# A change to a kernel

A Trainium2 kernel in Tile for eight cores. Each change is traced through the code before it is run; then its result is given, and at the end why.

## The inputs

From the reference program:

~~~python
D_MODEL = 1024
BATCH = 1
SEQ = 1024
DEPTH = 1
D_PLE = 256
RET_HEAD_DIM = 128
RET_WIDTH = D_MODEL // 2
RET_HEADS = RET_WIDTH // RET_HEAD_DIM
RET_CHUNK = 128
RWKV_HEAD_DIM = 64
RWKV_WIDTH = D_MODEL - RET_WIDTH
RWKV_HEADS = RWKV_WIDTH // RWKV_HEAD_DIM
DECAY_LORA = 64
AAA_LORA = 64
GATE_LORA = 128
D_FF = ((8 * D_MODEL + 3 * 256 - 1) // (3 * 256)) * 256
RET_COLS = 4 * RET_WIDTH
RWKV_COLS = 3 * RWKV_WIDTH + DECAY_LORA + AAA_LORA + GATE_LORA
IN_COLS = RET_COLS + RWKV_COLS
NORM_EPS = 1e-6
RET_GN_EPS = 1e-5
RWKV_GN_EPS = 64e-5
kernel_name = "hybrid_retention_rwkv7_parallel_heads"
_first_inputs = setup_float32
_narrow_inputs = setup_float32
~~~

The reference program's inputs, by name, type and shape, before any split over the cores:

~~~text
x: bfloat16 [1, 1024, 1024]
p: bfloat16 [1, 1, 1024, 256]
norm_mix_w: bfloat16 [1, 1024]
w_in: bfloat16 [1, 1024, 3840]
ret_norm_w: bfloat16 [1, 512]
rw_mu: bfloat16 [1, 1792]
rw_w0: bfloat16 [1, 512]
rw_w2: bfloat16 [1, 64, 512]
rw_a0: bfloat16 [1, 512]
rw_a2: bfloat16 [1, 64, 512]
rw_g2: bfloat16 [1, 128, 512]
rw_k_k: bfloat16 [1, 512]
rw_k_a: bfloat16 [1, 512]
rw_r_k: bfloat16 [1, 8, 64]
rw_ln_w: bfloat16 [1, 512]
rw_ln_b: bfloat16 [1, 512]
w_o: bfloat16 [1, 1024, 1024]
norm_ffn_w: bfloat16 [1, 1024]
w_gate: bfloat16 [1, 1024, 2816]
w_up: bfloat16 [1, 1024, 2816]
w_down: bfloat16 [1, 2816, 1024]
norm_ple_w: bfloat16 [1, 1024]
w_ple_gate: bfloat16 [1, 1024, 1024]
w_ple_up: bfloat16 [1, 256, 1024]
final_norm_w: bfloat16 [1024]
~~~

## The kernel

This version passes the check below. Parts that the changes do not touch are left out, as marked.

~~~python
from contextlib import ExitStack
import numpy as np
import ml_dtypes
import concourse.bass as bass
from concourse import mybir
BF = mybir.dt.bfloat16
F32 = mybir.dt.float32
ALU = mybir.AluOpType
ACT = mybir.ActivationFunctionType
ALL8 = ("core_a", "core_b", "hbm")
GROUPS = [list(range(8))]
LC = 0.5 * float(np.exp(-0.5))
# ... lines 13 to 26 left out
def _constants():
    bf = ml_dtypes.bfloat16
    i = np.arange(128)
    ident = np.eye(128, dtype=np.float32)
    rot = np.zeros((128, 128), np.float32)
# ... lines 32 to 46 left out
    ph = np.repeat(ang.astype(np.float32), 2)[:, None].astype(np.float64) * pos[None, :]
    trig = np.concatenate([np.cos(ph), np.sin(ph)], axis=1).astype(bf)
    lg = np.log(1.0 - 2.0 ** (-5.0 - np.arange(4)))
    rmask = np.stack([le * np.exp(-l * (i[:, None] + 1.0)) for l in lg]).astype(bf)
    rcol = np.stack(
# ... lines 52 to 54 left out
def kernel(tc, ins, outs):
    nc = tc.nc
    out = outs[0]
    V, S, G, PE, SP = nc.vector, nc.scalar, nc.gpsimd, nc.tensor, nc.sync
    pid = nc.partition_id()
    pack_np, trig_np, rmask_np, rcol_np = _constants()
    pack_d = nc.inline_tensor(pack_np, name="c_pack")
    trig_d = nc.inline_tensor(trig_np, name="c_trig")
    rmask_d = nc.inline_tensor(rmask_np, name="c_rmask")
    rcol_d = nc.inline_tensor(rcol_np, name="c_rcol")
    def mm(o, l, r, start=True, stop=True, skip=False):
        return PE.matmul(o, lhsT=l, rhs=r, start=start, stop=stop, skip_group_check=skip)
    chain = []
    def wdma(o, i, window=2):
        ins_ = SP.dma_start(out=o, in_=i)
        if len(chain) >= window:
            tc.add_manual_dep(
                ins_.ins,
                chain[-window].ins.name,
                mybir.DependencyInfo(mybir.DependencyClass.Sync, mybir.DependencyReason.DATA),
                reason="prefetch window",
            )
        chain.append(ins_)
        return ins_
    wpool = tc.sbuf_pool(name="weights", bufs=1, side="right")
    pool = tc.sbuf_pool(name="keep", bufs=1)
    with wpool as wp, pool as kp, ExitStack() as wu_stack:
        wg = wp.tile([128, 8, 2816], BF, name="wg")
# ... lines 83 to 89 stand in the diff
        gsb = kp.tile([128, 512], BF, name="gsb")
        ones = kp.tile([128, 128], BF, name="ones")
        mhalf = kp.tile([128, 8], F32, name="mhalf")
        eps = kp.tile([128, 2], F32, name="eps")
        fnw = kp.tile([128, 1024], BF, name="fnw")
        ident = pack[:, 0:128]
        rotm = pack[:, 128:256]
        lt = pack[:, 256:384]
        le = pack[:, 384:512]
        gt = pack[:, 512:640]
        sel1 = pack[:, 640:704]
# ... lines 101 to 111 stand in the diff
            w5 = pm.tile([128, 8, 256], BF, name="w5")
            w4 = pm.tile([128, 8, 128], BF, name="w4")
            w3 = pm.tile([128, 8, 128], BF, name="w3")
            wq = pm.tile([128, 8, 128], BF, name="wq")
            wk = pm.tile([128, 8, 128], BF, name="wk")
            wgate = p1.tile([128, 8, 512], BF, name="wgate")
            trig = pm.tile([128, 2048], BF, name="trig")
            rmask = p1.tile([128, 128], BF, name="rmask")
            rcol = p1.tile([128, 3], F32, name="rcol")
            wa2 = p1.tile([128, 64], BF, name="wa2")
            g2 = p1.tile([128, 512], BF, name="g2")
            po = p1.tile([128, 256], BF, name="po")
            wpu = p1.tile([128, 2, 1024], BF, name="wpu")
            lnw = p1.tile([128, 64], BF, name="lnw")
# ... lines 126 to 155 stand in the diff
            wdma(wgate[:], win[:, :, 1536:2048])
            wdma(g2[:], ins["rw_g2"][0])
            wdma(po[:], ins["p"][0, 0])
            wdma(wpu[:], ins["w_ple_up"][0].rearrange("(k p) f -> p k f", p=128))
            wor = ins["w_o"][0].rearrange("(k p) f -> p k f", p=128)
            for k in range(0, 8, 2):
                wdma(wo[:, k : k + 2], wor[:, k : k + 2])
            wgr = ins["w_gate"][0].rearrange("(k p) f -> p k f", p=128)
            wur = ins["w_up"][0].rearrange("(k p) f -> p k f", p=128)
            def wload(dst, src):
                for f0 in range(0, 2816, 512):
                    fn = min(512, 2816 - f0)
                    for k in range(0, 8, 4):
# ... lines 169 to 192 stand in the diff
                xnO = p1.tile([128, 8, 128], BF, name="xnO")
                V.tensor_tensor(
                    xnO[:], pt[:].rearrange("p (k t) -> p k t", k=8), vecf[:, 16:24].unsqueeze(2).broadcast_to([128, 8, 128]), op=ALU.mult
                )
                xnA = pm.tile([128, 9, 8, 128], BF, name="xnA")
                V.memset(xnA[:, 0, :, :], 0.0)
# ... lines 199 to 206 stand in the diff
                V.tensor_scalar(om[:, 6:7], vecf[:, 6:7], -1.0, None, op0=ALU.mult)
                V.tensor_scalar(om[:, 7:8], vecf[:, 7:8], 0.5, None, op0=ALU.mult)
# ... lines 209 to 216 stand in the diff
                                w[:, k, c0:c1],
                                xnA[:, 1 + 4 * h : 5 + 4 * h, k, :],
                                start=(k == 0),
# ... lines 220 to 232 stand in the diff
                for s in range(2):
                    P = slice(64 * s, 64 * s + 64)
                    t4 = p1.tile([128, 512], F32, name=f"t4{s}", tag="f", bufs=4)
                    hh = p1.tile([128, 512], BF, name=f"rk{s}")
                    for h in range(2):
                        H = slice(64 * h, 64 * h + 64)
                        S.activation(t4[H, :], ps4[P, h * 512 : (h + 1) * 512], ACT.Copy, scale=om[P, 0:1])
                    V.tensor_copy(hh[0:64, 0:1], t4[0:64, 0:1])
                    V.scalar_tensor_tensor(hh[0:64, 1:512], ps4[P, 0:511], vecf[P, 0:1], t4[0:64, 1:512], op0=ALU.mult, op1=ALU.add)
                    V.scalar_tensor_tensor(hh[64:128, :], ps4[P, 511:1023], vecf[P, 0:1], t4[64:128, :], op0=ALU.mult, op1=ALU.add)
                    rk.append(hh)
                r_, k_ = rk
                psz = one("psz")
                psa = one("psa")
                for h in range(2):
# ... lines 248 to 253 stand in the diff
                S.activation(ta[:], psa[:], ACT.Tanh, scale=0.5, bias=om[:, 5:6])
                onesf = p1.tile([128, 1], F32, name="onesf")
                V.memset(onesf[:], 1.0)
                gcum = p1.tile([128, 512], F32, name="gcum", tag="f", bufs=4)
                V.tensor_tensor_scan(gcum[:], thz[:], onesf[:].broadcast_to([128, 512]), 0.0, op0=ALU.add, op1=ALU.add)
                gv = gcum[:].rearrange("p (j t) -> p j t", j=4)
                cmid = p1.tile([128, 5], F32, name="cmid")
                V.tensor_copy(cmid[:, 0:4].unsqueeze(2), gv[:, :, 63:64])
                gc = p1.tile([128, 512], F32, name="gc", tag="f", bufs=4)
                V.tensor_tensor(gc[:].rearrange("p (j t) -> p j t", j=4), gv, cmid[:, 0:4].unsqueeze(2).broadcast_to([128, 4, 128]), op=ALU.subtract)
                ngp = p1.tile([128, 512], F32, name="ngp", tag="f", bufs=4)
                V.scalar_tensor_tensor(ngp[:], thz[:], 1.0, gc[:], op0=ALU.add, op1=ALU.subtract)
                Gp = p1.tile([128, 512], BF, name="Gp")
                Gi = p1.tile([128, 512], BF, name="Gi")
                Gf = p1.tile([128, 512], BF, name="Gf")
                S.activation(Gp[:], ngp[:], ACT.Exp, scale=LC)
                S.activation(Gi[:], gc[:], ACT.Exp, scale=LC)
                S.activation(Gf[:], gc[:], ACT.Exp, scale=-LC)
                ph = p1.tile([64, 12], F32, name="ph")
                V.tensor_tensor(ph[0:64, 0:3], cmid[0:64, 1:4], cmid[0:64, 0:3], op=ALU.subtract)
                V.tensor_tensor(ph[0:64, 8:9], gcum[0:64, 511:512], cmid[0:64, 3:4], op=ALU.subtract)
                V.tensor_copy(ph[0:64, 9:10], cmid[64:128, 0:1])
                V.tensor_tensor(ph[0:64, 3:4], ph[0:64, 8:9], ph[0:64, 9:10], op=ALU.add)
                V.tensor_tensor(ph[0:64, 4:7], cmid[64:128, 1:4], cmid[64:128, 0:3], op=ALU.subtract)
                S.activation(ph[0:64, 0:7], ph[0:64, 0:7], ACT.Exp, scale=-LC)
                def wt(n):
                    return p1.tile([128, 512], BF, name=n)
                kn, sq, at, am, bt, m_, kt, rt, rkk = (wt(n) for n in ("kn", "sq", "at", "am", "bt", "m_", "kt", "rt", "rkk"))
                bb, k2 = am, m_
                V.tensor_scalar(kn[:], k_[:], om[:, 6:7], None, op0=ALU.mult)
                V.tensor_scalar(am[:], ta[:], -0.5, -0.5, op0=ALU.mult, op1=ALU.add)
                V.tensor_scalar(m_[:], ta[:], om[:, 7:8], om[:, 8:9], op0=ALU.mult, op1=ALU.add)
# ... lines 286 to 288 left out
                V.tensor_tensor(at[:], kn[:], Gp[:], op=ALU.mult)
                V.tensor_tensor(bt[:], bb[:], Gi[:], op=ALU.mult)
# ... lines 291 to 298 stand in the diff
                S.copy(vT[0:64, :], ps3[0:64, :])
                V.tensor_copy(vT[64:128, 0:1], t3[64:128, 0:1])
                V.scalar_tensor_tensor(
                    vT[64:128, 1:1024], ps3[64:128, 0:1023], vecf[64:128, 2:3], t3[64:128, 1:1024], op0=ALU.mult, op1=ALU.add
                )
                pv = one("pv", BF, 1024)
                for c in range(8):
# ... lines 306 to 311 stand in the diff
                    mm(pn[:, 8 + 2 * j : 10 + 2 * j], rkk[:, j * 128 : (j + 1) * 128], rkw[:])
                n2 = p1.tile([128, 2, 4], F32, name="n2")
                sb = p1.tile([128, 2, 4], F32, name="sb")
                V.tensor_scalar(n2[:], pn[:, 0:8].rearrange("p (j h) -> p h j", h=2), 1e-24, None, op0=ALU.max)
                V.reciprocal(n2[:], n2[:])
                V.tensor_copy(sb[:], pn[:, 8:16].rearrange("p (j h) -> p h j", h=2))
                btok = p1.tile([128, 4, 128], BF, name="btok")
                ktok = p1.tile([128, 4, 128], BF, name="ktok")
                Wa = [p1.tile([128, 4, 128], BF, name=f"Wa{g}") for g in range(2)]
                for nm, src in (("a", at), ("b", bt), ("k", kt)):
                    ptt = one("pt" + nm, BF, 512)
# ... lines 323 to 332 left out
                X, XT, ARB, ARK = [], [], [], []
                for g in range(2):
# ... lines 335 to 358 left out
                    S.copy(xt0[:].rearrange("p j t -> p (j t)"), pxt[:])
                    psq = one(f"psq{g}", F32, 256)
                    for j in range(4):
                        mm(psq[:, j * 64 : (j + 1) * 64], akT[:, j, :], vtok[:, 4 * g + j, 64:128])
                    V.tensor_tensor(
                        Wa[g][:, :, 64:128],
                        psq[:].rearrange("p (j f) -> p j f", j=4),
                        n2[:, g, :].unsqueeze(2).broadcast_to([128, 4, 64]),
                        op=ALU.mult,
                    )
                    X.append(x0)
# ... lines 370 to 379 stand in the diff
                        for j in range(4):
                            mm(psW[g][:, j * 128 : (j + 1) * 128], XT[g][:, j, :], Wc[g][:, j, :], start=False, skip=True)
                        wn = p1.tile([128, 4, 128], BF, name=f"wn{g}{lev}", tag=f"wn{g}", bufs=2)
                        if lev < 6:
                            pxt = one(f"pq{g}")
# ... lines 385 to 387 left out
                            if lev < 5:
                                px = one(f"px{g}")
# ... lines 390 to 392 left out
                                V.tensor_copy(xnn[:].rearrange("p j t -> p (j t)"), px[:])
                                X[g] = xnn
# ... lines 395 to 402 stand in the diff
                for g in range(2):
                    psH = one(f"psH{g}")
                    mm(psH[0:64, :], sel1 if g else sel0, rt[:], skip=True)
                    for j in range(4):
                        mm(psH[0:64, j * 128 : (j + 1) * 128], Wc[g][:, j, 0:64], ARB[g][:, j, :], start=False, skip=True)
                    S.copy(HT[:, 4 * g : 4 * g + 4, :].rearrange("p j t -> p (j t)"), psH[0:64, :])
                    for j in range(4):
                        c = 4 * g + j
# ... lines 411 to 519 stand in the diff
                gth = p1.tile([128, 512], BF, name="gth")
                gw = p1.tile([128, 512], BF, name="gw")
                S.activation(gth[:], psg[:], ACT.Tanh, scale=0.5)
                V.tensor_scalar(gth[:], gth[:], 0.5, 0.5, op0=ALU.mult, op1=ALU.add)
                V.tensor_tensor(gw[:], psg[:], gth[:], op=ALU.mult)
                V.tensor_tensor(gw[:], gw[:], rnw[:], op=ALU.mult)
                gd = p1.tile([128, 128], F32, name="gd")
                gdb = p1.tile([128, 128], BF, name="gdb")
                S.activation(gd[:], psd[:, 1:129], ACT.Copy, scale=om[:, 3:4])
                V.scalar_tensor_tensor(gd[:], psd[:, 0:128], vecf[:, 3:4], gd[:], op0=ALU.mult, op1=ALU.add)
                S.activation(gd[:], gd[:], ACT.Tanh, scale=0.5)
                V.tensor_scalar(gdb[:], gd[:], 0.5, 0.5, op0=ALU.mult, op1=ALU.add)
                psg2 = one("psg2")
                mm(psg2[:], gdb[:], g2[:])
                S.copy(gsb[:], psg2[:])
                ptp = one("ptp", BF, 256)
                for k in range(2):
                    PE.transpose(ptp[:, k * 128 : (k + 1) * 128], po[:, k * 128 : (k + 1) * 128], ident)
                pT = p1.tile([128, 256], BF, name="pT")
                V.tensor_copy(pT[:], ptp[:])
                for h in range(2):
                    psu = one(f"psu{h}")
# ... lines 542 to 547 stand in the diff
                for n in range(4):
                    bs = p1.tile([128, 6], F32, name=f"br{n}", tag="br", bufs=4)
                    V.bn_stats(bs[:], yv[:, n, :])
                    V.bn_aggr(mvr[:, n, :], bs[:])
                rsr = p1.tile([128, 4], F32, name="rsr")
                V.tensor_scalar(rsr[:], mvr[:, :, 1], 1e-5, None, op0=ALU.add)
                G.tensor_tensor(rsr[:], rsr[:], mhalf[:, 0:4], op=ALU.pow)
                for n in range(4):
                    V.tensor_scalar(mr[:, n * 128 : (n + 1) * 128], yv[:, n, :], mvr[:, n, 0:1], rsr[:, n : n + 1], op0=ALU.subtract, op1=ALU.mult)
                V.tensor_tensor(mr[:], mr[:], gw[:], op=ALU.mult)
                pmr = one("pmr", BF, 512)
# ... lines 559 to 568 stand in the diff
                for n in range(4):
                    PE.transpose(pmw[:, n * 128 : (n + 1) * 128], mw[:, n * 128 : (n + 1) * 128], ident)
                V.tensor_copy(mixT[:, 4:8, :].rearrange("p n t -> p (n t)"), pmw[:])
        with tc.sbuf_pool(name="p2", bufs=1, reuse_waits="tile") as p2, tc.psum_pool(name="ps2", bufs=1) as pp:
            wdn = p2.tile([128, 22, 1024], BF, name="wdn")
            wpg = p2.tile([128, 8, 1024], BF, name="wpg")
            wdr = ins["w_down"][0].rearrange("(k p) f -> p k f", p=128)
            for k in range(0, 22, 2):
                wdma(wdn[:, k : k + 2], wdr[:, k : k + 2])
            wpr = ins["w_ple_gate"][0].rearrange("(k p) f -> p k f", p=128)
            for k in range(0, 8, 2):
                wdma(wpg[:, k : k + 2], wpr[:, k : k + 2])
# ... lines 581 to 597 left out
            pss = pp.tile([128, 128], F32, name="pssum", tag="misc", bufs=2)
            for k in range(8):
                mm(pss[:], ones[:], sf[:, k, :], start=(k == 0), stop=(k == 7))
            rF = p2.tile([128, 128], F32, name="rF")
            S.activation(rF[:], pss[:], ACT.Sqrt, scale=1.0 / 1024, bias=eps[:, 0:1])
            V.reciprocal(rF[:], rF[:])
            hT = p2.tile([128, 22, 128], BF, name="hT")
            def down(k):
                for f in range(8):
                    mm(px[f // 4][:, f % 4, :], wdn[:, k, f * 128 : (f + 1) * 128], hT[:, k, :], start=False, skip=True)
            prev = []
            for f0 in range(0, 22, 4):
# ... lines 610 to 616 stand in the diff
                rb = rF[:].unsqueeze(1).broadcast_to([128, nb, 128])
                tg = p2.tile([128, 4, 128], F32, name=f"tg{f0}", tag="tg", bufs=2)
                sg = p2.tile([128, 4, 128], BF, name=f"sg{f0}", tag="sg", bufs=2)
                tu = p2.tile([128, 4, 128], BF, name=f"tu{f0}", tag="tu", bufs=2)
                V.tensor_tensor(tg[:, 0:nb], pg[:, 0:nb], rb, op=ALU.mult)
                S.activation(sg[:, 0:nb], tg[:, 0:nb], ACT.Silu)
                V.tensor_tensor(tu[:, 0:nb], pu[:, 0:nb], rb, op=ALU.mult)
# ... lines 624 to 645 left out
            for h in range(2):
                C = slice(h * 512, (h + 1) * 512)
                pg = pp.tile([128, 512], F32, name=f"pgp{h}", tag="pg", bufs=2)
# ... lines 649 to 662 left out
            fin = wu_stack.enter_context(tc.sbuf_pool(name="fin", bufs=1, side="right", reuse_waits="tile"))
            yall = fin.tile([128, 8, 1024], BF, name="yall")
            with tc.collective(replica_groups=GROUPS, shared_outs=[yall[:]], sems=1) as cc:
                inc = cc.remote_dma_broadcast_einops(yall[:], yo[:], remote_sem=cc.sems[0], repeat="R p f -> S p R f")
                cc.wait_inc(cc.sems[0], inc, acquire=[yall[:]])
            SP.dma_start(out=out[0].rearrange("(c p) d -> p c d", p=128), in_=yall[:])
~~~

## The check

Each version is built for the chip and then run in the instruction-level simulator with its race detector on. The run must end, and the outputs must be finite and agree with the reference within bounds. A version can fail by a data race, a semaphore race, a deadlock, NaN or inf, wrong values, a read of memory that it has not written, or a refusal by the build. The simulator fills memory that was never written with NaN and refuses most reads of bytes that still belong to an earlier tile. Tile gives a tile its slot at its first write; tiles of one tag take their slots in the order in which the code first writes them, while other ready work may be reordered; a deadlock over slots is found when the kernel is built.

## Change 1, to the kernel above

~~~diff
--- before.py
+++ after.py
@@ -83,7 +83,8 @@
         wo = wp.tile([128, 8, 1024], BF, name="wo")
         pack = kp.tile([128, 770], BF, name="pack")
         xo = kp.tile([128, 1024], BF, name="xo")
-        vec = kp.tile([128, 40], BF, name="vec")
+        nmr = kp.tile([8, 128], BF, name="nmr")
+        vr = kp.tile([25, 128], BF, name="vr")
         vecf = kp.tile([128, 40], F32, name="vecf")
         mixT = kp.tile([128, 8, 128], BF, name="mixT")
         up = kp.tile([128, 1024], BF, name="up")
@@ -101,11 +102,8 @@
         sel0 = pack[:, 704:768]
         half = pack[:, 768:770]
         SP.dma_start(out=xo[:], in_=ins["x"][0])
-        V.memset(vec[:, 2:3], 0.0)
+        SP.dma_start(out=nmr[:], in_=ins["norm_mix_w"][0].rearrange("(k p) -> k p", p=128))
         SP.dma_start(out=pack[:], in_=pack_d[:, :])
-        SP.dma_start(out=vec[:, 16:24], in_=ins["norm_mix_w"][0].rearrange("(k p) -> p k", p=128))
-        def col(v, n=128):
-            return v.rearrange("(p o) -> p o", o=1)
         mu = ins["rw_mu"][0]
         with tc.sbuf_pool(name="p1", bufs=1) as p1, ExitStack() as pm_stack:
             pm = pm_stack.enter_context(tc.sbuf_pool(name="pm", bufs=1, side="right"))
@@ -126,30 +124,39 @@
             lnb = p1.tile([128, 64], BF, name="lnb")
             rnw = p1.tile([128, 512], BF, name="rnw")
             win = ins["w_in"][0].rearrange("(k p) c -> p k c", p=128)
-            SP.dma_start(out=w5[:], in_=win[:, :, 3584:3840])
-            S.dma_start(out=vec[:, 1:2], in_=col(mu[1536:1664]))
-            S.dma_start(out=vec[:, 3:4], in_=col(mu[1664:1792]))
+            V.memset(ones[:], 1.0)
+            V.memset(mhalf[:], -0.5)
+            V.memset(eps[:, 0:1], 1e-6)
+            V.memset(eps[:, 1:2], 64e-5)
+            sq0 = pm.tile([128, 1024], BF, name="sq0", tag="e2", bufs=4)
+            st = p1.tile([128, 8], F32, name="st")
+            S.activation(sq0[:], xo[:], ACT.Square, accum_out=st[:, 0:1])
+            def twice(n):
+                return vr[n : n + 1, :].rearrange("o (h f) -> o h f", h=2)
+            def dup(v):
+                return v.unsqueeze(1).broadcast_to([1, 2, 64])
+            wdma(w5[:, :, 0:128], win[:, :, 3584:3712])
+            SP.dma_start(out=vr[1:2, :], in_=mu[1536:1664].rearrange("(o p) -> o p", o=1))
+            SP.dma_start(out=vr[3:4, :], in_=mu[1664:1792].rearrange("(o p) -> o p", o=1))
+            SP.dma_start(out=twice(0), in_=mu[0:1024].rearrange("(o s w) -> o s w", o=1, s=2)[:, :, bass.ds(pid * 64, 64)])
+            SP.dma_start(out=twice(2), in_=dup(mu[bass.ds(1024 + pid * 64, 64)].rearrange("(o p) -> o p", o=1)))
             for n, name in ((4, "rw_w0"), (5, "rw_a0"), (6, "rw_k_k"), (7, "rw_k_a")):
-                for h in range(2):
-                    S.dma_start(out=vec[64 * h : 64 * h + 64, n : n + 1], in_=col(ins[name][0]))
-            for h in range(2):
-                S.dma_start(out=vec[64 * h : 64 * h + 64, 8:9], in_=col(ins["rw_r_k"][0, 0]))
+                S.dma_start(out=twice(n), in_=dup(ins[name][0:1, :]))
+            S.dma_start(out=twice(8), in_=dup(ins["rw_r_k"][0, 0:1, :]))
+            S.dma_start(out=vr[9:17, :], in_=ins["norm_ffn_w"][0].rearrange("(k p) -> k p", p=128))
+            S.dma_start(out=vr[17:25, :], in_=ins["norm_ple_w"][0].rearrange("(k p) -> k p", p=128))
             S.dma_start(out=wa2[0:64, :], in_=ins["rw_w2"][0])
             S.dma_start(out=wa2[64:128, :], in_=ins["rw_a2"][0])
-            SP.dma_start(out=vec[0:64, 0:1], in_=col(mu[bass.ds(pid * 64, 64)]))
-            SP.dma_start(out=vec[64:128, 0:1], in_=col(mu[bass.ds(512 + pid * 64, 64)]))
-            SP.dma_start(out=vec[64:128, 2:3], in_=col(mu[bass.ds(1024 + pid * 64, 64)]))
-            SP.dma_start(out=w4[:, :, 0:64], in_=win[:, :, bass.ds(2048 + pid * 64, 64)])
-            SP.dma_start(out=w4[:, :, 64:128], in_=win[:, :, bass.ds(2560 + pid * 64, 64)])
-            SP.dma_start(out=w3[:, :, 64:128], in_=win[:, :, bass.ds(3072 + pid * 64, 64)])
-            SP.dma_start(out=w3[:, :, 0:64], in_=win[:, :, bass.ds(1024 + pid * 64, 64)])
-            SP.dma_start(out=wq[:], in_=win[:, :, bass.ds((pid // 2) * 128, 128)])
-            SP.dma_start(out=wk[:], in_=win[:, :, bass.ds(512 + (pid // 2) * 128, 128)])
-            SP.dma_start(out=trig[:], in_=trig_d[:, :])
-            SP.dma_start(out=rmask[:], in_=rmask_d[bass.ds(pid // 2, 1), :, :].rearrange("o p f -> (o p) f"))
-            SP.dma_start(out=rcol[:], in_=rcol_d[bass.ds(pid // 2, 1), :, :].rearrange("o p f -> (o p) f"))
-            S.dma_start(out=vec[:, 24:32], in_=ins["norm_ffn_w"][0].rearrange("(k p) -> p k", p=128))
-            S.dma_start(out=vec[:, 32:40], in_=ins["norm_ple_w"][0].rearrange("(k p) -> p k", p=128))
+            wdma(w4[:, :, 0:64], win[:, :, bass.ds(2048 + pid * 64, 64)])
+            wdma(w4[:, :, 64:128], win[:, :, bass.ds(2560 + pid * 64, 64)])
+            wdma(w3[:, :, 64:128], win[:, :, bass.ds(3072 + pid * 64, 64)])
+            wdma(w3[:, :, 0:64], win[:, :, bass.ds(1024 + pid * 64, 64)])
+            wdma(wq[:], win[:, :, bass.ds((pid // 2) * 128, 128)])
+            wdma(wk[:], win[:, :, bass.ds(512 + (pid // 2) * 128, 128)])
+            wdma(trig[:], trig_d[:, :])
+            wdma(w5[:, :, 128:256], win[:, :, 3712:3840])
+            wdma(rmask[:], rmask_d[bass.ds(pid // 2, 1), :, :].rearrange("o p f -> (o p) f"))
+            wdma(rcol[:], rcol_d[bass.ds(pid // 2, 1), :, :].rearrange("o p f -> (o p) f"))
             wdma(lnw[:], ins["rw_ln_w"][0:1, :].partition_broadcast(128))
             wdma(lnb[:], ins["rw_ln_b"][0:1, :].partition_broadcast(128))
             wdma(rnw[:], ins["ret_norm_w"][0:1, :].partition_broadcast(128))
@@ -169,24 +176,19 @@
                         wdma(dst[:, k : k + 4, f0 : f0 + fn], src[:, k : k + 4, f0 : f0 + fn])
             wload(wg, wgr)
             wdma(fnw[:], ins["final_norm_w"].rearrange("(o d) -> o d", o=1).partition_broadcast(128))
-            V.memset(ones[:], 1.0)
-            V.memset(mhalf[:], -0.5)
-            V.memset(eps[:, 0:1], 1e-6)
-            V.memset(eps[:, 1:2], 64e-5)
             ps_ = tc.psum_pool(name="ps1", bufs=1)
             with ps_ as pp:
                 def big(n):
                     return pp.tile([128, 1024], F32, name=n, tag="big", bufs=2)
                 def one(n, dt=F32, w=512):
                     return pp.tile([128, w], dt, name=n, tag="one", bufs=4)
-                sq0 = pm.tile([128, 1024], BF, name="sq0", tag="e2", bufs=4)
-                st = p1.tile([128, 8], F32, name="st")
-                S.activation(sq0[:], xo[:], ACT.Square, accum_out=st[:, 0:1])
                 V.tensor_scalar(st[:, 1:2], st[:, 0:1], 1.0 / 1024, 1e-6, op0=ALU.mult, op1=ALU.add)
                 G.tensor_tensor(st[:, 2:3], st[:, 1:2], mhalf[:, 0:1], op=ALU.pow)
                 xn = pm.tile([128, 1024], BF, name="xn", tag="e2", bufs=4)
                 V.tensor_scalar(xn[:], xo[:], st[:, 2:3], None, op0=ALU.mult)
-                V.tensor_copy(vecf[:, 16:24], vec[:, 16:24])
+                pnm = one("pnm", BF, 40)
+                PE.transpose(pnm[:, 0:8], nmr[:], ident[0:8, 0:8])
+                V.tensor_copy(vecf[:, 16:24], pnm[:, 0:8])
                 pt = one("ptx", BF, 1024)
                 for k in range(8):
                     PE.transpose(pt[:, k * 128 : (k + 1) * 128], xn[:, k * 128 : (k + 1) * 128], ident)
@@ -199,8 +201,10 @@
                 with tc.collective(replica_groups=GROUPS, shared_outs=[xnA[:, 1:9]], sems=1) as cc:
                     inc = cc.remote_dma_broadcast_einops(xnA[:, 1:9], xnO[:], remote_sem=cc.sems[0], repeat="R p k t -> S p R k t")
                     cc.wait_inc(cc.sems[0], inc, acquire=[xnA[:, 1:9]])
-                V.tensor_copy(vecf[:, 0:9], vec[:, 0:9])
-                V.tensor_copy(vecf[:, 24:40], vec[:, 24:40])
+                pvr = one("pvr", BF, 40)
+                PE.transpose(pvr[:, 0:25], vr[:], ident[0:25, 0:25])
+                V.tensor_copy(vecf[:, 0:9], pvr[:, 0:9])
+                V.tensor_copy(vecf[:, 24:40], pvr[:, 9:25])
                 om = p1.tile([128, 10], F32, name="om")
                 V.tensor_scalar(om[:, 0:4], vecf[:, 0:4], -1.0, 1.0, op0=ALU.mult, op1=ALU.add)
                 V.tensor_scalar(om[:, 4:6], vecf[:, 4:6], 0.5, None, op0=ALU.mult)
@@ -209,8 +213,8 @@
                 V.tensor_scalar(om[:, 8:9], vecf[:, 7:8], -0.5, 1.0, op0=ALU.mult, op1=ALU.add)
                 rkw = p1.tile([128, 2], BF, name="rkw")
                 V.tensor_scalar(rkw[:], half, vecf[:, 8:9], None, op0=ALU.mult)
-                def proj(dst, w, c0=0, c1=128):
-                    for h in range(2):
+                def proj(dst, w, c0=0, c1=128, halves=(0, 1)):
+                    for h in halves:
                         for k in range(8):
                             mm(
                                 dst[:, h * 512 : (h + 1) * 512].rearrange("p (r t) -> p r t", r=4),
@@ -220,13 +224,18 @@
                                 stop=(k == 7),
                             )
                 ps5 = big("ps5")
-                proj(ps5, w5, 0, 128)
                 t5 = pm.tile([128, 1024], F32, name="t5", tag="tshift", bufs=1)
-                S.activation(t5[:], ps5[:], ACT.Copy, scale=om[:, 1:2])
                 h5 = pm.tile([128, 1024], BF, name="h5", tag="e2", bufs=4)
+                proj(ps5, w5)
+                for h in range(2):
+                    C = slice(h * 512, (h + 1) * 512)
+                    S.activation(t5[:, C], ps5[:, C], ACT.Copy, scale=om[:, 1:2])
                 V.tensor_copy(h5[:, 0:1], t5[:, 0:1])
-                V.scalar_tensor_tensor(h5[:, 1:1024], ps5[:, 0:1023], vecf[:, 1:2], t5[:, 1:1024], op0=ALU.mult, op1=ALU.add)
-                S.activation(h5[0:64, :], h5[0:64, :], ACT.Tanh)
+                V.scalar_tensor_tensor(h5[:, 1:512], ps5[:, 0:511], vecf[:, 1:2], t5[:, 1:512], op0=ALU.mult, op1=ALU.add)
+                V.scalar_tensor_tensor(h5[:, 512:1024], ps5[:, 511:1023], vecf[:, 1:2], t5[:, 512:1024], op0=ALU.mult, op1=ALU.add)
+                for h in range(2):
+                    C = slice(h * 512, (h + 1) * 512)
+                    S.activation(h5[0:64, C], h5[0:64, C], ACT.Tanh)
                 ps4 = big("ps4")
                 proj(ps4, w4)
                 rk = []
@@ -248,6 +257,8 @@
                     H = slice(64 * h, 64 * h + 64)
                     mm(psz[H, :], wa2[0:64, :], h5[0:64, h * 512 : (h + 1) * 512])
                     mm(psa[H, :], wa2[64:128, :], h5[64:128, h * 512 : (h + 1) * 512])
+                ps3 = big("ps3")
+                proj(ps3, w3)
                 thz = p1.tile([128, 512], F32, name="thz", tag="f", bufs=4)
                 ta = p1.tile([128, 512], BF, name="ta")
                 S.activation(thz[:], psz[:], ACT.Tanh, scale=0.5, bias=om[:, 4:5])
@@ -291,8 +302,6 @@
                 V.tensor_tensor(kt[:], k2[:], Gi[:], op=ALU.mult)
                 V.tensor_tensor(rt[:], r_[:], Gf[:], op=ALU.mult)
                 V.tensor_tensor(rkk[:], r_[:], k2[:], op=ALU.mult)
-                ps3 = big("ps3")
-                proj(ps3, w3)
                 t3 = pm.tile([128, 1024], F32, name="t3", tag="tshift", bufs=1)
                 vT = pm.tile([128, 1024], BF, name="vT", tag="e2", bufs=4)
                 S.activation(t3[64:128, :], ps3[64:128, :], ACT.Copy, scale=om[64:128, 2:3])
@@ -306,6 +315,24 @@
                     PE.transpose(pv[:, c * 128 : (c + 1) * 128], vT[:, c * 128 : (c + 1) * 128], ident)
                 vtok = p1.tile([128, 8, 128], BF, name="vtok")
                 S.copy(vtok[:].rearrange("p c f -> p (c f)"), pv[:])
+                prevc = p1.tile([128, 8], BF, name="prevc")
+                V.tensor_copy(prevc[:].unsqueeze(1), xnA[:, bass.ds(pid, 1), :, 127])
+                psd = one("psd", F32, 132)
+                for k in range(8):
+                    mm(psd[:, 1:129], w5[:, k, 128:256], xnO[:, k, :], start=(k == 0), stop=(k == 7))
+                for k in range(8):
+                    mm(psd[:, 0:1], w5[:, k, 128:256], prevc[:, k : k + 1], start=(k == 0), stop=(k == 7))
+                rot = []
+                for nm, w in (("q", wq), ("k", wk)):
+                    psr = big("ps" + nm)
+                    proj(psr, w)
+                    raw = pm.tile([128, 1024], BF, name="raw" + nm, tag="rp", bufs=6)
+                    S.copy(raw[:], psr[:])
+                    rc = pm.tile([128, 1024], BF, name="rc" + nm, tag="rp", bufs=6)
+                    rs2 = pm.tile([128, 1024], BF, name="rs" + nm, tag="rp", bufs=6)
+                    G.tensor_tensor(rc[:], raw[:], trig[:, 0:1024], op=ALU.mult)
+                    G.tensor_tensor(rs2[:], raw[:], trig[:, 1024:2048], op=ALU.mult)
+                    rot.append((rc, rs2))
                 pn = one("pn")
                 for j in range(4):
                     mm(pn[:, 2 * j : 2 * j + 2], sq[:, j * 128 : (j + 1) * 128], half)
@@ -370,10 +397,68 @@
                     XT.append(xt0)
                     ARB.append(rbT)
                     ARK.append(rkT)
-                psW = [big(f"psW{g}") for g in range(2)]
+                wu_box = []
+                yra = p1.tile([128, 8, 64], BF, name="yra")
+                def retention_steps():
+                    qk = []
+                    for nm, sc, (rc, rs2) in (("q", 1.0, rot[0]), ("k", 128.0**-0.5, rot[1])):
+                        rr = p1.tile([128, 1024], BF, name="rr" + nm)
+                        pr = big("pr" + nm)
+                        for h in range(2):
+                            T = slice(h * 512, (h + 1) * 512)
+                            mm(pr[:, T], ident, rc[:, T], stop=False)
+                            mm(pr[:, T], rotm, rs2[:, T], start=False)
+                        S.activation(rr[:], pr[:], ACT.Copy, scale=sc)
+                        qk.append(rr)
+                        if nm == "k":
+                            pm_stack.close()
+                            wup = wu_stack.enter_context(tc.sbuf_pool(name="wupool", bufs=1, side="right", reuse_waits="tile"))
+                            wu = wup.tile([128, 8, 2816], BF, name="wu")
+                            wload(wu, wur)
+                            wu_box.append(wu)
+                        yield
+                    qT, kT = qk
+                    pk = pp.tile([128, 1024], BF, name="pk", tag="big", bufs=2)
+                    for c in range(8):
+                        PE.transpose(pk[:, c * 128 : (c + 1) * 128], kT[:, c * 128 : (c + 1) * 128], ident)
+                    rktok = p1.tile([128, 8, 128], BF, name="rktok")
+                    S.activation(rktok[:].rearrange("p c d -> p (c d)"), pk[:], ACT.Copy, scale=rcol[:, 0:1])
+                    yield
+                    psU = big("psU")
+                    for c in range(7):
+                        mm(psU[:, c * 64 : (c + 1) * 64], rktok[:, c, :], vtok[:, c, 0:64])
+                    Rf = p1.tile([128, 8, 64], F32, name="Rf")
+                    Rb = p1.tile([128, 8, 64], BF, name="Rb")
+                    V.tensor_copy(Rf[:, 1, :], psU[:, 0:64])
+                    for c in range(1, 7):
+                        V.scalar_tensor_tensor(Rf[:, c + 1, :], Rf[:, c, :], rcol[:, 2:3], psU[:, c * 64 : (c + 1) * 64], op0=ALU.mult, op1=ALU.add)
+                    G.tensor_copy(Rb[:, 1:8, :], Rf[:, 1:8, :])
+                    yield
+                    pss = big("pss")
+                    for c in range(8):
+                        C = slice(c * 128, (c + 1) * 128)
+                        mm(pss[:, C], kT[:, C], qT[:, C])
+                    sm = p1.tile([128, 8, 128], BF, name="sm")
+                    V.tensor_tensor(sm[:], pss[:].rearrange("p (j t) -> p j t", j=8), rmask[:].unsqueeze(1).broadcast_to([128, 8, 128]), op=ALU.mult)
+                    yield
+                    psR = big("psR")
+                    for c in range(8):
+                        O = slice(c * 64, (c + 1) * 64)
+                        mm(psR[:, O], sm[:, c, :], vtok[:, c, 0:64], stop=(c == 0))
+                        if c > 0:
+                            mm(psR[:, O], qT[:, c * 128 : (c + 1) * 128], Rb[:, c, :], start=False)
+                    yr = p1.tile([128, 8, 64], BF, name="yr")
+                    S.activation(yr[:].rearrange("p c f -> p (c f)"), psR[:, 0:512], ACT.Copy, scale=rcol[:, 1:2])
+                    with tc.collective(replica_groups=GROUPS, shared_outs=[yra[:]], sems=1) as cc:
+                        inc = cc.remote_dma_broadcast_einops(yra[:], yr[:], remote_sem=cc.sems[0], rearrange="R p S f -> S p R f")
+                        cc.wait_inc(cc.sems[0], inc, acquire=[yra[:]])
+                    yield
+                ret = retention_steps()
+                psWW = big("psWW")
+                psW = [psWW[:, 512 * g : 512 * g + 512] for g in range(2)]
                 Wc = []
                 for g in range(2):
-                    mm(psW[g][:, 0:512], ident, Wa[g][:].rearrange("p j f -> p (j f)"), skip=True)
+                    mm(psW[g], ident, Wa[g][:].rearrange("p j f -> p (j f)"), skip=True)
                     Wc.append(Wa[g])
                 for lev in range(7):
                     for g in range(2):
@@ -395,8 +480,9 @@
                             S.copy(xtn[:].rearrange("p j t -> p (j t)"), pxt[:])
                             XT[g] = xtn
                         eng = V if g == 0 else S
-                        (V.tensor_copy if g == 0 else S.copy)(wn[:].rearrange("p j f -> p (j f)"), psW[g][:, 0:512])
+                        (V.tensor_copy if g == 0 else S.copy)(wn[:].rearrange("p j f -> p (j f)"), psW[g])
                         Wc[g] = wn
+                    next(ret, None)
                 HT = p1.tile([64, 8, 128], BF, name="HT")
                 MT = p1.tile([64, 8, 64], BF, name="MT")
                 psM = one("psM")
@@ -411,109 +497,6 @@
                         mm(psM[0:64, c * 64 : (c + 1) * 64], Wc[g][:, j, 0:64], btok[:, j, 64 * g : 64 * g + 64], stop=False)
                         mm(psM[0:64, c * 64 : (c + 1) * 64], sel0, sel0, start=False)
                 V.tensor_copy(MT[:].rearrange("p c f -> p (c f)"), psM[0:64, :])
-                psS = big("psS")
-                psY = big("psY")
-                for c in range(8):
-                    g, j = divmod(c, 4)
-                    O = slice(c * 64, (c + 1) * 64)
-                    mm(psS[0:64, O], btok[:, j, 64 * g : 64 * g + 64], Wc[g][:, j, 64:128], start=(c == 0), skip=True)
-                    mm(psS[0:64, O], ktok[:, j, 64 * g : 64 * g + 64], vtok[:, c, 64:128], start=False, skip=True)
-                for c in range(8):
-                    g, j = divmod(c, 4)
-                    O = slice(c * 64, (c + 1) * 64)
-                    mm(psY[:, O], ARB[g][:, j, :], Wc[g][:, j, 64:128], start=(c == 0), skip=True)
-                    mm(psY[:, O], ARK[g][:, j, :], vtok[:, c, 64:128], start=False, skip=True)
-                bv = p1.tile([128, 8, 64], BF, name="bv")
-                V.tensor_tensor(bv[:], vtok[:, :, 64:128], sb[:].rearrange("p h j -> p (h j)").unsqueeze(2).broadcast_to([128, 8, 64]), op=ALU.mult)
-                V.tensor_tensor(bv[:], bv[:], lnb[:].unsqueeze(1).broadcast_to([128, 8, 64]), op=ALU.add)
-                mv = p1.tile([128, 8, 2], F32, name="mv")
-                for c in range(8):
-                    O = slice(c * 64, (c + 1) * 64)
-                    if c > 0:
-                        Sc = p1.tile([64, 64], BF, name=f"S{c}", tag="Sc", bufs=3)
-                        V.tensor_scalar(Sc[:], psS[0:64, (c - 1) * 64 : c * 64], ph[0:64, c - 1 : c], None, op0=ALU.mult)
-                        if c < 7:
-                            mm(psS[0:64, O], MT[:, c, :], Sc[:], start=False, skip=True)
-                        mm(psY[:, O], HT[:, c, :], Sc[:], start=False, skip=True)
-                ysb = p1.tile([128, 8, 64], BF, name="ysb")
-                for c in range(8):
-                    O = slice(c * 64, (c + 1) * 64)
-                    bs = p1.tile([128, 6], F32, name=f"bs{c}", tag="bs", bufs=4)
-                    V.bn_stats(bs[:], psY[:, O])
-                    V.bn_aggr(mv[:, c, :], bs[:])
-                rs = p1.tile([128, 8], F32, name="rs")
-                S.activation(rs[:], mv[:, :, 1], ACT.Sqrt, bias=eps[:, 1:2])
-                V.reciprocal(rs[:], rs[:])
-                for c in range(8):
-                    O = slice(c * 64, (c + 1) * 64)
-                    V.tensor_scalar(ysb[:, c, :], psY[:, O], mv[:, c, 0:1], rs[:, c : c + 1], op0=ALU.subtract, op1=ALU.mult)
-                V.tensor_tensor(ysb[:], ysb[:], lnw[:].unsqueeze(1).broadcast_to([128, 8, 64]), op=ALU.mult)
-                V.tensor_tensor(ysb[:], ysb[:], bv[:], op=ALU.add)
-                prevc = p1.tile([128, 8], BF, name="prevc")
-                V.tensor_copy(prevc[:].unsqueeze(1), xnA[:, bass.ds(pid, 1), :, 127])
-                psd = one("psd", F32, 132)
-                for k in range(8):
-                    mm(psd[:, 1:129], w5[:, k, 128:256], xnO[:, k, :], start=(k == 0), stop=(k == 7))
-                for k in range(8):
-                    mm(psd[:, 0:1], w5[:, k, 128:256], prevc[:, k : k + 1], start=(k == 0), stop=(k == 7))
-                qk = []
-                for nm, w, sc in (("q", wq, 1.0), ("k", wk, 128.0**-0.5)):
-                    psr = big("ps" + nm)
-                    proj(psr, w)
-                    raw = pm.tile([128, 1024], BF, name="raw" + nm, tag="e2", bufs=4)
-                    S.copy(raw[:], psr[:])
-                    rc = pm.tile([128, 1024], BF, name="rc" + nm, tag="e2", bufs=4)
-                    rs2 = pm.tile([128, 1024], BF, name="rs" + nm, tag="e2", bufs=4)
-                    V.tensor_tensor(rc[:], raw[:], trig[:, 0:1024], op=ALU.mult)
-                    V.tensor_tensor(rs2[:], raw[:], trig[:, 1024:2048], op=ALU.mult)
-                    rr = p1.tile([128, 1024], BF, name="rr" + nm)
-                    for h in range(2):
-                        T = slice(h * 512, (h + 1) * 512)
-                        pr = one(f"pr{nm}{h}")
-                        mm(pr[:], ident, rc[:, T], stop=False)
-                        mm(pr[:], rotm, rs2[:, T], start=False)
-                        S.activation(rr[:, T], pr[:], ACT.Copy, scale=sc)
-                    qk.append(rr)
-                qT, kT = qk
-                pm_stack.close()
-                wup = wu_stack.enter_context(tc.sbuf_pool(name="wupool", bufs=1, side="right", reuse_waits="tile"))
-                wu = wup.tile([128, 8, 2816], BF, name="wu")
-                wload(wu, wur)
-                pk = one("pk", BF, 1024)
-                for c in range(8):
-                    PE.transpose(pk[:, c * 128 : (c + 1) * 128], kT[:, c * 128 : (c + 1) * 128], ident)
-                rktok = p1.tile([128, 8, 128], BF, name="rktok")
-                S.activation(rktok[:].rearrange("p c d -> p (c d)"), pk[:], ACT.Copy, scale=rcol[:, 0:1])
-                psU = one("psU")
-                for c in range(7):
-                    mm(psU[:, c * 64 : (c + 1) * 64], rktok[:, c, :], vtok[:, c, 0:64])
-                Rf = p1.tile([128, 8, 64], F32, name="Rf")
-                Rb = p1.tile([128, 8, 64], BF, name="Rb")
-                V.tensor_copy(Rf[:, 1, :], psU[:, 0:64])
-                for c in range(1, 7):
-                    V.scalar_tensor_tensor(Rf[:, c + 1, :], Rf[:, c, :], rcol[:, 2:3], psU[:, c * 64 : (c + 1) * 64], op0=ALU.mult, op1=ALU.add)
-                S.copy(Rb[:, 1:8, :], Rf[:, 1:8, :])
-                psR = one("psR")
-                for g in range(2):
-                    pss = one(f"pss{g}")
-                    for j in range(4):
-                        c = 4 * g + j
-                        C = slice(c * 128, (c + 1) * 128)
-                        mm(pss[:, j * 128 : (j + 1) * 128], kT[:, C], qT[:, C])
-                    sm = p1.tile([128, 4, 128], BF, name=f"sm{g}", tag="sm", bufs=2)
-                    V.tensor_tensor(sm[:], pss[:].rearrange("p (j t) -> p j t", j=4), rmask[:].unsqueeze(1).broadcast_to([128, 4, 128]), op=ALU.mult)
-                    for j in range(4):
-                        c = 4 * g + j
-                        O = slice(c * 64, (c + 1) * 64)
-                        mm(psR[:, O], sm[:, j, :], vtok[:, c, 0:64], stop=(c == 0))
-                        if c > 0:
-                            mm(psR[:, O], qT[:, c * 128 : (c + 1) * 128], Rb[:, c, :], start=False)
-                yr = p1.tile([128, 8, 64], BF, name="yr")
-                S.activation(yr[:].rearrange("p c f -> p (c f)"), psR[:], ACT.Copy, scale=rcol[:, 1:2])
-                yra = p1.tile([128, 8, 64], BF, name="yra")
-                with tc.collective(replica_groups=GROUPS, shared_outs=[yra[:]], sems=1) as cc:
-                    inc = cc.remote_dma_broadcast_einops(yra[:], yr[:], remote_sem=cc.sems[0], rearrange="R p S f -> S p R f")
-                    cc.wait_inc(cc.sems[0], inc, acquire=[yra[:]])
                 psg = one("psg")
                 for k in range(8):
                     mm(psg[:], xnO[:, k, :], wgate[:, k, :], start=(k == 0), stop=(k == 7))
@@ -542,6 +525,51 @@
                     for k in range(2):
                         mm(psu[:], pT[:, k * 128 : (k + 1) * 128], wpu[:, k, h * 512 : (h + 1) * 512], start=(k == 0), stop=(k == 1))
                     S.copy(up[:, h * 512 : (h + 1) * 512], psu[:])
+                psSY = big("psSY")
+                psS, psY = psSY[:, 0:512], psSY[:, 512:1024]
+                for c in range(8):
+                    g, j = divmod(c, 4)
+                    O = slice(c * 64, (c + 1) * 64)
+                    mm(psS[0:64, O], btok[:, j, 64 * g : 64 * g + 64], Wc[g][:, j, 64:128], start=(c == 0), skip=True)
+                    mm(psS[0:64, O], ktok[:, j, 64 * g : 64 * g + 64], vtok[:, c, 64:128], start=False, skip=True)
+                for c in range(8):
+                    g, j = divmod(c, 4)
+                    O = slice(c * 64, (c + 1) * 64)
+                    mm(psY[:, O], ARB[g][:, j, :], Wc[g][:, j, 64:128], start=(c == 0), skip=True)
+                    mm(psY[:, O], ARK[g][:, j, :], vtok[:, c, 64:128], start=False, skip=True)
+                bv = p1.tile([128, 8, 64], BF, name="bv")
+                V.tensor_tensor(bv[:], vtok[:, :, 64:128], sb[:].rearrange("p h j -> p (h j)").unsqueeze(2).broadcast_to([128, 8, 64]), op=ALU.mult)
+                V.tensor_tensor(bv[:], bv[:], lnb[:].unsqueeze(1).broadcast_to([128, 8, 64]), op=ALU.add)
+                mv = p1.tile([128, 8, 2], F32, name="mv")
+                ysb = p1.tile([128, 8, 64], BF, name="ysb")
+                rs = p1.tile([128, 8], F32, name="rs")
+                def stats(c):
+                    bs = p1.tile([128, 6], F32, name=f"bs{c}", tag="bs", bufs=4)
+                    V.bn_stats(bs[:], psY[:, c * 64 : (c + 1) * 64])
+                    V.bn_aggr(mv[:, c, :], bs[:])
+                    if c % 4 == 3:
+                        Q = slice(c - 3, c + 1)
+                        V.tensor_scalar(rs[:, Q], mv[:, Q, 1], 64e-5, None, op0=ALU.add)
+                        G.tensor_tensor(rs[:, Q], rs[:, Q], mhalf[:, 0:4], op=ALU.pow)
+                for c in range(8):
+                    O = slice(c * 64, (c + 1) * 64)
+                    if c > 0:
+                        Sc = p1.tile([64, 64], BF, name=f"S{c}", tag="Sc", bufs=3)
+                        V.tensor_scalar(Sc[:], psS[0:64, (c - 1) * 64 : c * 64], ph[0:64, c - 1 : c], None, op0=ALU.mult)
+                        if c < 7:
+                            mm(psS[0:64, O], MT[:, c, :], Sc[:], start=False, skip=True)
+                        mm(psY[:, O], HT[:, c, :], Sc[:], start=False, skip=True)
+                        stats(c - 1)
+                stats(7)
+                for c in range(8):
+                    O = slice(c * 64, (c + 1) * 64)
+                    V.tensor_scalar(ysb[:, c, :], psY[:, O], mv[:, c, 0:1], rs[:, c : c + 1], op0=ALU.subtract, op1=ALU.mult)
+                V.tensor_tensor(ysb[:], ysb[:], lnw[:].unsqueeze(1).broadcast_to([128, 8, 64]), op=ALU.mult)
+                V.tensor_tensor(ysb[:], ysb[:], bv[:], op=ALU.add)
+                yw = p1.tile([128, 8, 64], BF, name="yw")
+                with tc.collective(replica_groups=GROUPS, shared_outs=[yw[:]], sems=1) as cc:
+                    inc = cc.remote_dma_broadcast_einops(yw[:], ysb[:], remote_sem=cc.sems[0], rearrange="R p S f -> S p R f")
+                    cc.wait_inc(cc.sems[0], inc, acquire=[yw[:]])
                 yv = yra[:].rearrange("p (n e) f -> p n (e f)", n=4)
                 mr = p1.tile([128, 512], BF, name="mr")
                 mvr = p1.tile([128, 4, 2], F32, name="mvr")
@@ -559,10 +587,6 @@
                 for n in range(4):
                     PE.transpose(pmr[:, n * 128 : (n + 1) * 128], mr[:, n * 128 : (n + 1) * 128], ident)
                 V.tensor_copy(mixT[:, 0:4, :].rearrange("p n t -> p (n t)"), pmr[:])
-                yw = p1.tile([128, 8, 64], BF, name="yw")
-                with tc.collective(replica_groups=GROUPS, shared_outs=[yw[:]], sems=1) as cc:
-                    inc = cc.remote_dma_broadcast_einops(yw[:], ysb[:], remote_sem=cc.sems[0], rearrange="R p S f -> S p R f")
-                    cc.wait_inc(cc.sems[0], inc, acquire=[yw[:]])
                 mw = p1.tile([128, 512], BF, name="mw")
                 V.tensor_tensor(mw[:], yw[:].rearrange("p r f -> p (r f)"), gsb[:], op=ALU.mult)
                 pmw = one("pmw", BF, 512)
@@ -610,7 +634,7 @@
                 nb = min(4, 22 - f0)
                 pg = pp.tile([128, 4, 128], F32, name=f"pg{f0}", tag="pg", bufs=2)
                 pu = pp.tile([128, 4, 128], F32, name=f"pu{f0}", tag="pu", bufs=2)
-                for dst, w in ((pg, wg), (pu, wu)):
+                for dst, w in ((pg, wg), (pu, wu_box[0])):
                     for b in range(nb):
                         for k in range(8):
                             mm(dst[:, b, :], w[:, k, (f0 + b) * 128 : (f0 + b + 1) * 128], xf[:, k, :], start=(k == 0), stop=(k == 7))
~~~

### Trace

1. Hunks in order.
- `vec` becomes `nmr` [8,128] and `vr` [25,128] in `keep`.
- Column loads become row loads; early loads move into `wdma`; memsets, `sq0` and `st` move up.
- `pnm` and `pvr` (tag "one") hold PE transposes that feed `vecf`.
- `proj` gains `halves`; the `ps5` and `h5` work is split by half; `ps3` moves up.
- `prevc`, `psd` and the q/k projections move ahead of `pn`; new tag "rp" has 6 buffers in `pm`; the trig products go to `G`.
- Retention becomes a generator stepped in the level loop. It closes `pm` and opens `wu`; `psWW` holds both halves of W.
- The `psS`/`psY` block moves later into `psSY`, the statistics change, the `yw` collective moves up, and `wu_box[0]` replaces `wu`.

2. Is every row of `vr` written before the transpose reads rows 0 to 24? Rows 1 and 3 come from `mu[1536:1664]` and `mu[1664:1792]`. Row 0 is `twice(0)`, with s=0 giving `mu[pid*64...]` and s=1 giving `mu[512+pid*64...]`. Row 2 is a duplicate of the 1024 slice; 4 to 7 come from the loop; 8 from `rw_r_k`; 9 to 16 and 17 to 24 from the norm weights. That is 25 rows. Row 2 now fills partitions 0 to 63 with mu instead of zero, but the readers are `om[64:128, 2:3]` and `vecf[64:128, 2:3]`. All rows are covered.

3. `PE.transpose(pvr[:, 0:25], vr[:], ident[0:25, 0:25])` has K=25, an output of [128,25] and bf16 in and out. The Trainium skill's PSUM page states that an odd count of 2-byte elements zeroes the half-word after the last. That is column 25 of a 40-wide tile; the copies read 0:9 and 9:25. The second copy starts at byte 18, element-aligned, which the same page allows for reads. `pnm` has 8 columns, an even count. The destinations `vecf[:, 0:9]`, `16:24` and `24:40` cover every column read in the printed lines.

4. Moved names: `mhalf` and `eps` are now set earlier; `st[:, 0:1]` comes from the moved activation, before `V.tensor_scalar(st[:, 1:2]...)`. `t5` is written in both halves, then `h5` column 0, 1:512 and 512:1024, with `ps5[:, 511:1023]` supplying the shifted column 511. Each of these instructions has only one PSUM input. No column is missing.

5. PSUM tag "big": two slots of 4096 bytes, two banks each. First-write order is ps5, ps4, ps3, psq, psk, psWW, prq, prk, pk, psU, pss, psR, psSY. `psk` frees its slot at `S.copy(raw...)`. `psWW` holds one slot through level 6, so retention has the other one: prq at level 0, prk at 1, pk at 2, psU at 3, pss at 4, psR at 5; at level 6 `next(ret, None)` finds the generator ended. Each is freed by reads that do not need `psWW`. `psSY` is first written after both are released. No cycle arises here.

6. Tag "one" has four slots. `psd` is now held from before `pn` until `gd` reads it after the loop. Printed levels hold `pq` and `px` beside it; after the loop `psM` and `psH` make three with `psd`. Then `psg` is the third or fourth, and `gd` needs only `psd`, `om` and `vecf`. Some tiles of the group loop are left out, so their peak cannot be counted; those printed are each copied out at once.

7. Accumulation: `psW[0]` and `psW[1]` are columns 0:512 and 512:1024 of F32, one 2 KiB bank each, so a start in one does not clear the other's bits. `psS` and `psY` likewise have a bank each, with start only at c=0. `psd[:, 0:1]` starts after `psd[:, 1:129]` has finished; bits are cleared but data stays. In `psR`, each column block starts and finishes before the next start in that bank.

8. Are statistics taken too soon? At c=1 the HT product for block 1 is issued and `stats(0)` runs; block 0 has no such product. At c=4 `stats(3)` runs after block 3's product from the previous trip, and forms `rs[:, 0:4]`. `stats(7)` follows the loop and forms `rs[:, 4:8]`. Same-bank accesses by two engines are serialized by Tile. The power operation is on SBUF tiles in `G`, legal for that engine.

9. Does any reader of `pm` come after `pm_stack.close()`? At level 1 the k products read `rc` and `rs2` before the close. `w5`, `xnA`, `wq`, `wk`, `trig` and `vT` have their last printed reads earlier still. Later `psg` uses `xnO` and `wgate`, both in `p1`. `wupool` has `reuse_waits="tile"`, so loads into those bytes wait for their readers. `wu_box` is filled at level 1, before the FFN reads it.

10. Space. `pm`: w5 4096, w4/w3/wq/wk 8192, trig 4096, xnA 18432, e2 8192, tshift 4096, rp 12288: 59392 bytes. With `weights` at 61440 the right side is 120832. `keep` is about 11776. `p1` as printed is about 77344, and left-out tiles (ARB, ARK, X, XT among them) add at least 8192. If the whole of `p1` stood beside `pm`, the sum would be 218144 against about 208 KiB (212992), over by 5152.

11. Step 10 counts tiles that are made only after `pm` closes. At the close the printed `p1` tiles are those up to `Wa` (47616), `wn` 4096, `yra` 1024 and `rr` 4096: 56832. With `keep` and the right side that is 189440, leaving about 23552 for left-out tiles. After the close `wu` takes 45056, so 89120 + 106496 = 195616, leaving about 17376. Whether the pool grows in this way or reserves its full extent at once is not settled by the printed lines, so this stays a risk and not a finding.

12. Collectives: the order xnA, yra, yw is alike on all cores, each with its own block and wait. `yr` and `ysb` are written whole before they are sent. Removed SP loads reappear in `wdma`, whose manual dependency points two loads back, always earlier in the chain.

13. Weighing: no printed line shows a certain fault. The riskiest new access is `wu` loading over `pm` during the level loop; `reuse_waits="tile"` together with the last reads before `pm_stack.close()` closes it. The leading residual risk is SBUF space at build, then slots of tag "one" held by `psd`. The forecast is that the version passes.

Verdict before the run: it passes the check (chance of passing: 71 in 100).

### Result

The version was refused by the build.

~~~text
ValueError: Not enough space for pool "pm" with 58 kb per partition, max_allocated=0 in MemoryType.SB. There was 46.8125 kb per partition left
Pool allocated at kernel.py:124
~~~

## Trying a fix

The message says that "pm" asks for 58 kb per partition while 46.8125 kb, 47936 bytes, is left. From the code: w5 4096, w4, w3, wq and wk 8192, trig 4096, xnA 18432, e2 8192, tshift 4096 and rp 12288, in all 59392 bytes. The new tag "rp" with bufs=6 set the fault off; without it "pm" needs 47104. A repair must save 11456 bytes, so with the other tiles as they are not even one rp slot of 2048 fits. Sharing "e2" with six tiles would make the last two wait for products read in the level loop. The sine product can overwrite raw after the cosine product has read it, which leaves four tiles for the four slots of "e2", whose earlier tiles have their last printed uses before that.

~~~diff
--- before.py
+++ after.py
@@ -327,11 +327,10 @@
                     psr = big("ps" + nm)
                     proj(psr, w)
-                    raw = pm.tile([128, 1024], BF, name="raw" + nm, tag="rp", bufs=6)
+                    raw = pm.tile([128, 1024], BF, name="raw" + nm, tag="e2", bufs=4)
                     S.copy(raw[:], psr[:])
-                    rc = pm.tile([128, 1024], BF, name="rc" + nm, tag="rp", bufs=6)
-                    rs2 = pm.tile([128, 1024], BF, name="rs" + nm, tag="rp", bufs=6)
+                    rc = pm.tile([128, 1024], BF, name="rc" + nm, tag="e2", bufs=4)
                     G.tensor_tensor(rc[:], raw[:], trig[:, 0:1024], op=ALU.mult)
-                    G.tensor_tensor(rs2[:], raw[:], trig[:, 1024:2048], op=ALU.mult)
-                    rot.append((rc, rs2))
+                    G.tensor_tensor(raw[:], raw[:], trig[:, 1024:2048], op=ALU.mult)
+                    rot.append((rc, raw))
                 pn = one("pn")
                 for j in range(4):
~~~

"pm" falls to 47104 bytes, 832 below the space left, and wu with 45056 fits there after the close. rawq, rcq, rawk and rck follow sq0, xn, h5 and vT in "e2", so none waits for the level loop. The in-place product has equal input and output addresses, so each Q7 core keeps to its own partitions. Remaining risks are the later pools, "keep" having grown by roughly 430 bytes, and the slot of tag "one" that psd holds through the left-out group lines. Chance of passing: 72 in 100.

The patched version passed the check.

The run confirms that fitting `pm` removes the refusal, though the patched version was not run on a chip. The patch cures the fault and gives up the separate sine tile: that product must follow the cosine product, and both are on `G`. "the last two wait" is false. With six tiles in "e2", `rck` could take the slot of `rawq`; only `rsk` would wait for the level loop. No other printed place needs mending.

## Why change 1 failed

The rule is that a pool needs room for its whole extent when it is placed, beside the pools open with it. `pm` stands beside `weights`, `keep` and `p1`. The passing kernel was protected by having no "rp": its six rotary tiles used "e2", and `pm` took 46 kb. The change from `vec` to `nmr` and `vr` costs `keep` only 416 padded bytes more.

On a chip. The build refuses this version, so no program exists and nothing reaches a chip.

The trace in hindsight. Step 11 went wrong. Step 10 had the right test, "over by 5152", and the right size of `pm`. Step 11 then set it aside because some tiles of `p1` are made only after `pm` closes, and summed the tiles alive at the close. That assumes that pools grow tile by tile, and nothing printed supports it. If 212992 is the builder's limit, the message puts `p1` at 91840 bytes. Step 11's printed tiles come to 56832, so its reading would need 35008 bytes of left-out tiles, against the 23552 that it had room for. The run does not test this by itself, since the patch shrinks only `pm`.

The recount of printed `p1` tiles gives 77344, as the trace had. With whole pools the printed sum is 209952, only about 2,900 under about 212,800. `ARB[g]` and `ARK[g]` are used for both groups after the loop, four tiles of 1024 bytes by their [128, 4, 128] bf16 use, so they alone exceed that. The sum of 85536 for `p1` in step 10 was a lower bound.

Step 13 named SBUF space as the residual risk but still forecast a pass. Step 12 was too broad, though without effect here: the removed `SP` loads of `mu` and `norm_mix_w` reappear as plain `SP.dma_start` row loads, not in `wdma`.

To carry over. When a change makes a pool that is open beside others larger, by a tile, a tag or more buffers, add up every pool open with it at its full extent, including tiles first written after another pool closes. A total already over the limit is a finding.
